# A change to a kernel

A Trainium2 kernel in raw Bass. Each change is traced through the code before it is run; then its result is given, and at the end why.

## The inputs

From the reference program:

~~~python
D_MODEL = 1024
BATCH = 1
SEQ = 256
DEPTH = 2
CHUNK = 64
N_A = DEPTH // 2
N_B = DEPTH - N_A
N_DENSE = (DEPTH + 1) // 2
N_MOE = DEPTH // 2
CONV_WIDTH = 31
HEAD_DIM = 64
N_HEADS = D_MODEL // HEAD_DIM
N_KV_HEADS = 4
GROUP = N_HEADS // N_KV_HEADS
WINDOW_CHUNKS = 2
NUM_BUCKETS = 32
MAX_DISTANCE = 128
D_FF = 2816
N_EXPERTS = 8
TOP_K = 2
D_FF_EXPERT = 3584
EPS = 1e-6
kernel_name = "yoco_conformer_swa_sink_moe"
_drawn_inputs = setup_inputs
def setup_inputs(seed: int = 0) -> dict:
    key = jax.random.key(seed)
    ks = jax.random.split(key, 32)
    f32 = jnp.float32
    def nrm(k, shape, fan_in):
        return jax.random.normal(k, shape, f32) * (fan_in ** -0.5)
    def gain(k, shape):
        return jnp.ones(shape, f32) + 0.01 * jax.random.normal(k, shape, f32)
    def small(k, shape, scale=0.01):
        return scale * jax.random.normal(k, shape, f32)
    D = D_MODEL
    return {
        "x": jax.random.normal(ks[0], (BATCH, SEQ, D), f32),
        "norm_mix_g": gain(ks[1], (DEPTH, D)),
        "norm_ffn_g": gain(ks[2], (DEPTH, D)),
        "conv_pw1_w": nrm(ks[3], (N_A, D, 2 * D), D),
        "conv_pw1_b": small(ks[4], (N_A, 2 * D)),
        "conv_dw_w": nrm(ks[5], (N_A, CONV_WIDTH, D), CONV_WIDTH),
        "conv_dw_b": small(ks[6], (N_A, D)),
        "conv_ln_g": gain(ks[7], (N_A, D)),
        "conv_ln_b": small(ks[8], (N_A, D)),
        "conv_pw2_w": nrm(ks[9], (N_A, D, D), D),
        "conv_pw2_b": small(ks[10], (N_A, D)),
        "kv_norm_g": gain(ks[11], (D,)),
        "w_k": nrm(ks[12], (D, N_KV_HEADS * HEAD_DIM), D),
        "w_v": nrm(ks[13], (D, N_KV_HEADS * HEAD_DIM), D),
        "w_q": nrm(ks[14], (N_B, D, N_HEADS * HEAD_DIM), D),
        "attn_sinks": small(ks[15], (N_B, N_HEADS), 0.5),
        "w_o": nrm(ks[16], (N_B, N_HEADS * HEAD_DIM, D), N_HEADS * HEAD_DIM),
        "rel_bias": small(ks[17], (NUM_BUCKETS, N_HEADS), 0.5),
        "ffd_w_gate": nrm(ks[18], (N_DENSE, D, D_FF), D),
        "ffd_w_up": nrm(ks[19], (N_DENSE, D, D_FF), D),
        "ffd_w_down": nrm(ks[20], (N_DENSE, D_FF, D), D_FF),
        "moe_router_w": nrm(ks[21], (N_MOE, D, N_EXPERTS), D),
        "moe_router_b": small(ks[22], (N_MOE, N_EXPERTS)),
        "moe_w_gate": nrm(ks[23], (N_MOE, N_EXPERTS, D, D_FF_EXPERT), D),
        "moe_w_up": nrm(ks[24], (N_MOE, N_EXPERTS, D, D_FF_EXPERT), D),
        "moe_w_down": nrm(ks[25], (N_MOE, N_EXPERTS, D_FF_EXPERT, D), D_FF_EXPERT),
        "final_norm_g": gain(ks[26], (D,)),
    }
def setup_inputs(seed=0):
    import zlib
    import numpy as np
    out = dict(_drawn_inputs(seed))
    spreads = {}
    factors = {'kv_norm_g': 8.0,
     'attn_sinks': 64.0,
     'final_norm_g': 31.468,
     'conv_ln_b': 2.895,
     'moe_router_b': 8.0}
    for name, (base, spread) in spreads.items():
        noise = np.random.default_rng([zlib.crc32(name.encode()), seed]).standard_normal(out[name].shape)
        drawn = base * np.exp(spread * noise) if base else spread * noise
        out[name] = __import__('jax').numpy.asarray(drawn.astype(out[name].dtype))
    for name, factor in factors.items():
        out[name] = (out[name] * factor).astype(out[name].dtype)
    return out
~~~

## The kernel

This version passes the check below. Parts that the changes do not touch are left out, as marked.

~~~python
import math
from contextlib import ExitStack
import numpy as np
import concourse.bass as bass
from concourse import mybir
P = 128
S = 256
D = 1024
TT = S // P
DC = D // P
HALF = 512
CONV = 31
CHUNK = 64
# ... lines 14 to 21 left out
EB = F_EXP // HALF
# ... lines 23 to 34 left out
U_MOE = U_O + O_UNITS
# ... lines 36 to 60 left out
def expert_units():
# ... lines 62 to 65 left out
    return [(kind, b, part) for kind, b in order for part in range(2)]
# ... lines 67 to 76 left out
def trunk(nc, x, norm_mix_g, norm_ffn_g, conv_pw1_w, conv_pw1_b, conv_dw_w, conv_dw_b, conv_ln_g,
# ... lines 78 to 81 left out
    with ctx:
        def sb(name, shape, dt=F32):
            return ctx.enter_context(nc.sbuf_tensor(name, shape, dt))
        def sem(name):
            return ctx.enter_context(nc.semaphore(name))
# ... lines 87 to 93 left out
        hnl = sb("hnl", [P, TT, D], F32R)
        yh = sb("yh", [P, D], F32R)
        yl = sb("yl", [P, D], F32R)
        pick = sb("pick", [P, TT, P], F32R)
        placeT = sb("placeT", [P, S], F32R)
        gate_slot = sb("gate_slot", [P, 1])
        xg_rows = sb("xg_rows", [P, D])
# ... lines 101 to 104 left out
        gB = sb("gB", [P, D])
        rw = sb("rw", [P, DC, E])
        nsinks = sb("nsinks", [P, HEADS])
        X = sb("X", [P, TT, D])
# ... lines 109 to 118 left out
        rstd = sb("rstd", [P, 5, TT])
        mhalf = sb("mhalf", [P, TT])
        eps = sb("eps", [P, 1])
        warm = sb("warm", [P, 2])
        small = sb("small", [P, 236])
        tab = sb("tab", [P, 64], I32)
        PB = [ctx.enter_context(nc.psum_tensor(f"bank{b}", [P, HALF], F32)) for b in range(8)]
        scratch = nc.dram_tensor("bias_scratch", [HEADS, CHUNK, DELTAS], F32).ap()
        hT = R1[:, :].rearrange("p (k s) -> p k s", k=DC)
        hTh, hTl = (part[:, CHUNK:].rearrange("p (k s) -> p k s", k=DC) for part in (high, low))
# ... lines 129 to 156 left out
        xgh = low[:, CHUNK:CHUNK + D].rearrange("p (k s) -> p k s", k=DC)
        xgl = low[:, CHUNK + D:CHUNK + 2 * D].rearrange("p (k s) -> p k s", k=DC)
        hn = prob[:, :, :, :, :].rearrange("p b t h k -> p b (t h k)")
        hnh = high[:, CHUNK:CHUNK + TT * D].rearrange("p (t d) -> p t d", t=TT)
        hrT = R2[:, 0:2048].rearrange("p (k s) -> p k s", k=DC)
        act = R3[:, 0:512]
        pickg = R3[:, 1280:1536].rearrange("p (t s) -> p t s", t=TT)
        iota = R3[:, 2816:3072]
# ... lines 165 to 171 left out
        logit, best, first, second = by_tile(0), by_tile(16), by_tile(32), by_tile(48)
        bestf, mask, rankm, comb = by_tile(64), by_tile(80), by_tile(96), by_tile(112)
        gap, gexp, g1, g2 = col(128, 2), col(130, 2), col(132, 2), col(134, 2)
# ... lines 175 to 225 left out
        k_evicted = sem("k_evicted")
        v_evicted = sem("v_evicted")
        kv_pads = sem("kv_pads")
        router_in = sem("router_in")
        scores_done = sem("scores_done")
        biased = sem("biased")
        nmax_ready = sem("nmax_ready")
        exp_done = sem("exp_done")
        rden_ready = sem("rden_ready")
        prob_ready = sem("prob_ready")
        pT_done = sem("pT_done")
        pT_act = sem("pT_act")
        pv_done = sem("pv_done")
        o_ready = sem("o_ready")
        hn_ready = sem("hn_ready")
        hnh_ready = sem("hnh_ready")
        hnl_ready = sem("hnl_ready")
        hrT_done = sem("hrT_done")
        hrT_act = sem("hrT_act")
        hrT_dve = sem("hrT_dve")
        logits_done = sem("logits_done")
        dgap = sem("gap_ready")
# ... lines 248 to 253 stand in the diff
        rows_ready = sem("rows_ready")
        gathered = sem("gathered")
        xgh_ready = sem("xgh_ready")
        xgl_ready = sem("xgl_ready")
        gates_ready = sem("gates_ready")
        counts_done = sem("counts_done")
        rwg_ready = sem("rwg_ready")
        nsinks_ready = sem("nsinks_ready")
        bias_cut = sem("bias_cut")
        q_high = sem("q_high")
        q_low = sem("q_low")
        q_ready = sem("q_ready")
        h_high = sem("h_high")
        h_low = sem("h_low")
        facth_ready = sem("facth_ready")
        factl_ready = sem("factl_ready")
        oh_ready = sem("oh_ready")
        wh_ready = sem("wh_ready")
        wl_ready = sem("wl_ready")
        halves_used = sem("halves_used")
        ath_ready = sem("ath_ready")
        place_done = sem("place_done")
# ... lines 276 to 297 left out
        dense_at = {u: U_FFD + n for n, u in enumerate(dense_units())}
        expert_at = {u: U_MOE + n for n, u in enumerate(expert_units())}
# ... lines 300 to 321 left out
        def _(sp):
# ... lines 323 to 332 left out
            for j in range(4):
                load(U_PW1 + 2 * j, pw1[:, :, 256 * j:256 * j + 256], 8)
                load(U_PW1 + 2 * j + 1, pw1[:, :, D + 256 * j:D + 256 * j + 256], 8)
# ... lines 336 to 346 left out
            for n, (kind, i) in enumerate(dense_units()):
# ... lines 348 to 364 left out
            def load_pass(i, e):
                for u, (kind, b, part) in enumerate(expert_units()):
                    n = U_MOE + u
                    split_done(sp, n - RING, 1, i)
                    if kind == "d":
                        dst = slot(n).rearrange("p (k f) -> p k f", k=2)
                        src = md[bass.ds(e, 1), :, 4 * b + 2 * part:4 * b + 2 * part + 2, :]
                    else:
                        dst = slot(n).rearrange("p (k f) -> p k f", k=4)
                        src = (mg if kind == "g" else mu)[bass.ds(e, 1), :, 4 * part:4 * part + 4,
                                                          HALF * b:HALF * (b + 1)]
# ... lines 376 to 387 left out
            for t in range(TT):
                for half in range(2):
                    cols = slice(half * HALF, (half + 1) * HALF)
# ... lines 391 to 394 left out
        def _(pool):
            pool.memset(ident[:, :], 0.0).then_inc(consts, 1)
            pool.memset(ones[:, :], 1.0 / D).then_inc(consts, 1)
            pool.memset(mhalf[:, :], -0.5).then_inc(consts, 1)
            pool.memset(eps[:, :], EPS).then_inc(consts, 1)
# ... lines 400 to 403 left out
            def root(n, t):
                pool.wait_ge(ms_ready, TT * n + t + 1)
                pool.tensor_tensor(rstd[:, n, t:t + 1], ms[:, n, t:t + 1], mhalf[:, t:t + 1],
# ... lines 407 to 425 left out
            pool.iota(iota_i, pattern=[[1, S]], base=0, channel_multiplier=0).then_inc(consts, 1)
# ... lines 427 to 435 left out
                              ap=[[DELTAS - 1, CHUNK], [CHUNK * DELTAS, GROUP], [1, BAND]])
                for r in range(2):
                    for t in range(TT):
                        pool.dma_start(bias[64 * r:64 * r + 64, g % 2, t, :, :], src).then_inc(bias_in[g], 16)
            def cut_bias(g):
                pool.wait_ge(bias_in[g], 64)
                pool.memset(bias[0:64, g % 2, 0, :, 0:CHUNK], -1e30).then_inc(bias_cut, 1)
            load_bias(0)
            load_bias(1)
            cut_bias(0)
            cut_bias(1)
            for g in range(KV_HEADS):
                pool.wait_ge(rden_ready, g + 1)
                for t in range(TT):
                    pool.tensor_tensor(prob[:, g % 2, t], prob[:, g % 2, t],
                                       spread(softm[:, g, 5, t, :].rearrange("p (h a) -> p h a", a=1), 2, BAND),
                                       ALU.mult).then_inc(prob_ready, 1)
                if g < 2:
                    pool.wait_ge(biased, 2 * g + 2)
                    load_bias(g + 2)
                    cut_bias(g + 2)
            for t in range(TT):
# ... lines 458 to 463 stand in the diff
        def _(sa):
            vectors = [(CV_MIX0, norm_mix_g.rearrange("l (k p) -> (l k) p", p=P)),
                       (CV_FFN0, norm_ffn_g.rearrange("l (k p) -> (l k) p", p=P)),
                       (CV_KV, kv_norm_g.rearrange("(k p) -> k p", p=P)),
                       (CV_PW1B, conv_pw1_b.rearrange("l (k p) -> (l k) p", p=P)),
                       (CV_DWB, conv_dw_b.rearrange("l (k p) -> (l k) p", p=P)),
                       (CV_LNG, conv_ln_g.rearrange("l (k p) -> (l k) p", p=P)),
                       (CV_LNB, conv_ln_b.rearrange("l (k p) -> (l k) p", p=P))]
            for r, src in vectors:
                sa.dma_start(cvrows[r:r + src.shape[0], :], src).then_inc(params_in, 16)
            def norm_square(n, t, junk):
                if n == 0:
                    sa.wait_ge(x_in[t], 16)
                else:
                    sa.wait_ge(x_upd, 4 * (n - 1) + 2 * (t + 1))
                sa.activation(junk[:, t * D:(t + 1) * D], X[:, t, :], ACT.Square,
                              accum_out=ss[:, n, t:t + 1]).then_inc(squares, 1)
            def norm_squares(n, junk):
                for t in range(TT):
                    norm_square(n, t, junk)
            def norm_out(n, dst, gain):
                for k in (0, 1, 4, 5):
# ... lines 486 to 490 left out
            tap_list = list(enumerate(matrix_taps()))
# ... lines 492 to 520 left out
            sa.activation(warm[:, 0:1], eps[:, 0:1], ACT.Sqrt).then_inc(tables, 1)
            for t in range(TT):
                for part, (lo, hi) in enumerate(((0, DVE_CHUNKS), (DVE_CHUNKS, DC))):
                    sa.wait_ge(vc_ready, 2 * t + part + 1)
                    sa.activation(tokens(sq[:, lo:hi, :], t), tokens(vA if part == 0 else vB, t),
                                  ACT.Square).then_inc(sq_ready, 1)
            for t in range(TT):
                sa.wait_ge(var_done, t + 1)
                sa.activation(ln_std[:, t * P:(t + 1) * P], PB[3 - t][:, 0:P], ACT.Sqrt,
                              bias=eps[:, 0:1]).then_inc(std_ready, 1)
            sa.activation(warm[:, 1:2], eps[:, 0:1], ACT.Silu).then_inc(tables, 1)
            for t in range(TT):
                for c in range(DC):
                    sa.wait_ge(vn_ready, 2 * t + (1 if c < DVE_CHUNKS else 2))
                    sa.activation(tokens(sq[:, c, :], t), tokens(v_chunk(c), t), ACT.Silu,
# ... lines 536 to 557 left out
            for i in range(FB):
# ... lines 559 to 561 left out
                sa.activation(fsil[:, i % 2, :], PB[4][:, :], ACT.Silu).then_inc(fsil_ready, 1)
# ... lines 563 to 605 left out
            exps(0)
            queries(2)
            high_parts(U_O)
            exps(1)
            queries(3)
            probs_T(0)
            high_parts(U_O + 1)
            probs_T(1)
            exps(2)
            exps(3)
            probs_T(2)
            high_parts(U_O + 2)
            probs_T(3)
            high_parts(U_O + 3)
            high_parts(expert_at["g", 0, 0])
            def router_in_T(t):
                sa.wait_ge(hrT_done, t + 1)
                sa.copy(tokens(hrT[:, 0:4, :], t), PB[4 + 2 * t][:, :].rearrange("p (k s) -> p k s", k=4))\
                    .then_inc(hrT_act, 1)
            def token_high(t):
                sa.wait_ge(hn_ready, t + 1)
                sa.wait_ge(rstd_ready, 3 * TT + t + 1)
# ... lines 628 to 643 stand in the diff
                    sa.wait_ge(gathered, 2 * i + q + 1)
                    sa.copy(xgh[:, 4 * q:4 * q + 4, :], PB[5 + q][:, :].rearrange("p (k s) -> p k s", k=4))\
                        .then_inc(xgh_ready, 1)
            def split_high(i, kind, b):
                for part in range(2):
                    high_parts(expert_at[kind, b, part], i)
            def silu(i, b):
                product_done(sa, expert_at["g", b, 1], i)
                sa.activation(act, PB[0][:, :], ACT.Silu).then_inc(sil_ready, 1)
            def act_high(i, b):
# ... lines 654 to 659 stand in the diff
                split_high(i, "u", 1)
                act_high(i, 0)
                silu(i, 1)
                split_high(i, "d", 0)
                sa.wait_ge(place_done, i + 1)
                sa.copy(placeT[:, :], PB[7][:, 0:S]).then_inc(place_ready, 1)
                sa.copy(gate_slot[:, :], PB[7][:, S:S + 1]).then_inc(place_ready, 1)
                for b in range(2, EB):
                    split_high(i, "g", b)
                    split_high(i, "u", b)
                    act_high(i, b - 1)
                    silu(i, b)
                    split_high(i, "d", b - 1)
                high_parts(expert_at["d", EB - 1, 0], i)
                act_high(i, EB - 1)
                take_rows(i + 1)
                high_parts(expert_at["d", EB - 1, 1], i)
                take_xg(i + 1)
                if not last:
                    split_high(i + 1, "g", 0)
                product_done(sa, expert_at["d", EB - 1, 1], i)
                sa.wait_ge(place_ready, 2 * i + 2)
# ... lines 682 to 688 stand in the diff
            final = sa.value_load(tab[0:1, 33:34], min_val=E - 1, max_val=MAX_PASSES - 1)
            with sa.Fori(0, final) as i:
                expert_pass(i, False)
            with sa.Fori(final, passes) as i:
                expert_pass(i, True)
            for t in range(TT):
                sa.wait_ge(x_final, t + 1)
                sa.activation(R1[:, t * D:(t + 1) * D], X[:, t, :], ACT.Square,
                              accum_out=ss[:, 4, t:t + 1]).then_inc(squares, 1)
        @block.tensor
        def _(pe):
            used = [0]
            def consume(ins):
                used[0] += 1
                ins.then_inc(units_used, 1)
            def keep_busy(bank, n):
                for _ in range(n):
                    pe.matmul(PB[bank][:, 0:P], ident[:, :], ident[:, :], start=True, stop=True)
            pe.wait_ge(consts, 6)
            keep_busy(1, 17)
            pe.wait_ge(params_in, 16 * 7)
            pe.transpose(PB[0][:, 0:CV_ROWS], cvrows, ident[0:CV_ROWS, 0:CV_ROWS]).then_inc(cv_T, 1)
            def norm_T(n):
# ... lines 712 to 754 left out
            for m, (c, w) in enumerate(matrix_taps()):
# ... lines 756 to 765 left out
            keep_busy(1, 10)
# ... lines 767 to 772 left out
            keep_busy(1, 10)
            for t in range(TT):
                for k in range(DC):
# ... lines 776 to 779 left out
                    for half in range(2):
                        mm = pe.matmul(x_bank(t, half)[:, :], tokens(sq[:, k, :], t),
                                       w[:, k % 2, half * HALF:(half + 1) * HALF], start=(k == 0),
# ... lines 783 to 787 left out
            keep_busy(7, 10)
            def three_passes(out_bank, a, b, start, stop, **kw):
                for n, (lhs, rhs) in enumerate(((a[0], b[0]), (a[1], b[0]), (a[0], b[1]))):
# ... lines 791 to 805 left out
            def row_product(n, banks, act_parts, first, last):
                order = [(h, t) for h in range(2) for t in range(TT)]
                if last:
                    order = [(h, t) for t in range(TT) for h in range(2)]
                for h, t in order:
                    if t == 0:
                        split_done(pe, n, h)
                    for half in range(2):
                        mm = three_passes(banks(t, half)[:, :],
                                          [a[:, h, t * P:(t + 1) * P] for a in act_parts],
                                          parts(n, h, slice(half * HALF, (half + 1) * HALF)),
                                          first and h == 0, last and h == 1)
                    if t == 1:
                        mm.then_inc(halves_used, 1)
                    elif last and h == 1:
# ... lines 821 to 912 left out
            values(1)
            scores(2)
            scores(3)
            out_product(0)
            out_product(1)
            values(2)
            values(3)
            out_product(2)
            out_product(3)
            for t in range(TT):
                pe.wait_ge(x_upd, B_X + 2 * (t + 1))
                for k in range(DC):
                    mm = pe.transpose(PB[4 + 2 * t + k // 4][:, k % 4 * P:(k % 4 + 1) * P], X[:, t, k * P:(k + 1) * P],
                                      ident[:, :])
                mm.then_inc(hrT_done, 1)
                if t == 0:
                    keep_busy(0, 3)
            pe.wait_ge(rwg_ready, 1)
            for t in range(TT):
                pe.wait_ge(hrT_act, t + 1)
                pe.wait_ge(hrT_dve, t + 1)
                for k in range(DC):
# ... lines 935 to 941 stand in the diff
            pe.matmul(PB[2][:, E:2 * E], tri, mask[:, 1, :], start=True, stop=False)
            pe.matmul(PB[2][:, E:2 * E], ones[:, :], mask[:, 0, :], start=False, stop=True).then_inc(rank_done, 1)
            pe.matmul(PB[3][:, 0:E], ones[:, :], mask[:, 0, :], start=True, stop=False)
            pe.matmul(PB[3][:, 0:E], ones[:, :], mask[:, 1, :], start=False, stop=True).then_inc(counts_done, 1)
            keep_busy(7, 4)
            def gather(i):
                pe.wait_ge(slots_ready, i + 1)
                for half in range(2):
                    for t in range(TT):
                        for n, part in enumerate((hnh, hnl)):
                            mm = pe.matmul(PB[5 + half][:, :], pick[:, t, :],
                                           part[:, t, half * HALF:(half + 1) * HALF],
                                           start=(t == 0 and n == 0), stop=(t == 1 and n == 1))
# ... lines 955 to 961 stand in the diff
                    mm.then_inc(gathered, 1)
            def expert_in(i, kind, b):
                bank = PB[0 if kind == "g" else 1]
                if b:
                    pe.wait_ge(sil_ready if kind == "g" else act_ready, i * EB + b)
                for part in range(2):
                    n = expert_at[kind, b, part]
                    if kind == "g" and b == 0:
                        pe.wait_ge(xgl_ready, 2 * i + (part + 1))
                    for h in range(2):
                        split_done(pe, n, h, i)
                        for q in range(2):
                            k = 4 * part + 2 * h + q
                            mm = three_passes(bank[:, :], (xgh[:, k, :], xgl[:, k, :]),
                                              parts(n, h, slice(q * HALF, (q + 1) * HALF)), k == 0, k == DC - 1)
                        mm.then_inc(halves_used, 1)
            def expert_out(i, b, parts_of=range(2)):
                pe.wait_ge(atl_ready, i * EB + (b + 1))
                for part in parts_of:
                    n = expert_at["d", b, part]
                    for h in range(2):
                        split_done(pe, n, h, i)
                        j = 2 * part + h
                        for half in range(2):
                            mm = three_passes(PB[3 + half][:, :], (ath[:, j, :], atl[:, j, :]),
                                              parts(n, h, slice(half * HALF, (half + 1) * HALF)),
# ... lines 988 to 994 left out
            def combine(i, t, banks=(5, 6)):
                for half in range(2):
# ... lines 997 to 1000 left out
                    for n, part in enumerate((yh, yl)):
                        mm = pe.matmul(PB[banks[half]][:, :], placeT[:, t * P:(t + 1) * P],
                                       part[:, half * HALF:(half + 1) * HALF], start=(n == 0), stop=(n == 1))
                    mm.then_inc(o_done, 1)
            def expert_pass(i, last):
                pe.wait_ge(gates_ready, i + 1)
                for t in range(TT):
                    pe.matmul(PB[7][:, S:S + 1], pickg[:, t, :], ones[:, 0:1], start=(t == 0), stop=(t == TT - 1))
                for t in range(TT):
                    mm = pe.transpose(PB[7][:, t * P:(t + 1) * P], pick[:, t, :].bitcast(F32), ident[:, :])
                mm.then_inc(place_done, 1)
                for b in range(1, EB):
                    expert_in(i, "g", b)
                    transpose_act(i, b - 1)
                    expert_in(i, "u", b)
                    expert_out(i, b - 1)
                transpose_act(i, EB - 1)
                gather(i + 1)
                expert_out(i, EB - 1, (0,))
                gather_T(i + 1)
                expert_out(i, EB - 1, (1,))
                if not last:
                    expert_in(i + 1, "g", 0)
                combine(i, 0)
                if not last:
                    expert_in(i + 1, "u", 0)
# ... lines 1027 to 1036 stand in the diff
            passes = pe.value_load(tab[0:1, 32:33], min_val=E, max_val=MAX_PASSES)
            final = pe.value_load(tab[0:1, 33:34], min_val=E - 1, max_val=MAX_PASSES - 1)
            with pe.Fori(0, final) as i:
                expert_pass(i, False)
            with pe.Fori(final, passes) as i:
                expert_pass(i, True)
            assert used[0] == U_FFD
        @block.vector
        def _(ve):
            chain = [0]
            def link(ins):
                chain[0] += 1
                ins.then_inc(dve, 1)
                ve.wait_ge(dve, chain[0])
            def mean_square(n, t):
                ve.wait_ge(squares, TT * n + t + 1)
                ve.tensor_scalar(ms[:, n, t:t + 1], ss[:, n, t:t + 1], 1.0 / D, EPS, ALU.mult, ALU.add)\
                    .then_inc(ms_ready, 1)
            def root_done(n, t):
                ve.wait_ge(rstd_ready, TT * n + t + 1)
            def scale_diag(n, t):
                root_done(n, t)
                ve.tensor_scalar(diag[:, t, :], ident[:, :], rstd[:, n, t:t + 1], None, ALU.mult)\
                    .then_inc(diag_ready, 1)
            def norm_out(n, dst, gain):
                for k in (2, 3, 6, 7):
                    ve.wait_ge(xT_done, 4 * n + k // 2 + 1)
                    ve.tensor_scalar(dst[:, k, :], xT_bank(k), cv[:, gain + k:gain + k + 1], None, ALU.mult)\
                        .then_inc(hT_dve, 1)
            def add_mix(n, t):
# ... lines 1067 to 1070 left out
                for half in range(2):
                    xs = X[:, t, half * HALF:(half + 1) * HALF]
                    ve.tensor_tensor(xs, x_bank(t, half)[:, :], xs, ALU.add).then_inc(x_upd, 1)
            mean_square(0, 0)
            mean_square(0, 1)
# ... lines 1076 to 1089 left out
            for t in range(TT):
                ve.tensor_tensor(X[:, t, :], X[:, t, :], pw2_bias, ALU.add).then_inc(x_biased, 1)
            ve.wait_ge(cv_ready, 2)
            def glu(c):
                ve.wait_ge(sig_ready, c + 1)
                ve.scalar_tensor_tensor(out=upad[:, c, CONV - 1:], in0=PB[c // 2 % 2][:, (c % 2) * S:(c % 2 + 1) * S],
                                        scalar=cv[:, CV_PW1B + c:CV_PW1B + c + 1], in1=sig[:, c % 2, :],
                                        op0=ALU.add, op1=ALU.mult).then_inc(glu_ready, 1)
            def conv_tap(c, w):
                v = v_chunk(c)
                if w == 0:
                    ins = ve.tensor_scalar(v, upad[:, c, 0:S], dw[:, c, 0:1], cv[:, CV_DWB + c:CV_DWB + c + 1],
                                           ALU.mult, ALU.add)
                else:
                    ins = ve.scalar_tensor_tensor(out=v, in0=upad[:, c, w:w + S], scalar=dw[:, c, w:w + 1], in1=v,
                                                  op0=ALU.mult, op1=ALU.add)
                return ins
# ... lines 1107 to 1111 left out
            for m, (c, w) in enumerate(vector_taps()):
# ... lines 1113 to 1120 left out
                ins = conv_tap(c, w)
                if w == CONV - 1:
                    ins.then_inc(v_dve, 1)
                else:
                    ins.then_inc(dve, 1)
# ... lines 1126 to 1134 left out
            for t in range(TT):
                ve.wait_ge(std_ready, t + 1)
                link(ve.reciprocal(tokens(ln_rstd, t), tokens(ln_std, t)))
                r = tokens(ln_rstd, t).rearrange("p (a s) -> p a s", a=1)
                ve.wait_ge(vc_ready, 2 * t + 2)
                ve.tensor_tensor(tokens(vA, t), tokens(vA, t), spread(r, 1, DVE_CHUNKS), ALU.mult)\
                    .then_inc(vn_ready, 1)
                ve.tensor_tensor(tokens(vB, t), tokens(vB, t), spread(r, 1, PE_CHUNKS), ALU.mult)\
                    .then_inc(vn_ready, 1)
            def low_parts(n, later=0):
                for h in range(2):
                    ve.wait_ge(wh_ready, later * PASS_HALVES + (half_no(n, h) + 1))
                    ve.tensor_tensor(wl[:, place(n, h), :], ring_half(n, h), wh[:, place(n, h), :].bitcast(F32),
                                     ALU.subtract).then_inc(wl_ready, 1)
            norm_parts = [0]
            def norm_low(high_part, low_part, gain):
                for k in range(DC):
# ... lines 1152 to 1154 left out
                    ve.scalar_tensor_tensor(out=low_part[:, k, :], in0=xT_bank(k), scalar=cv[:, gain + k:gain + k + 1],
                                            in1=high_part[:, k, :].bitcast(F32), op0=ALU.mult,
                                            op1=ALU.subtract).then_inc(h_low, 1)
            ve.wait_ge(router_in, 32)
            ve.tensor_tensor(rw[:, :, :], rw[:, :, :],
                             spread(cv[:, CV_FFN1:CV_FFN1 + DC].rearrange("p (k a) -> p k a", a=1), 2, E),
                             ALU.mult).then_inc(rwg_ready, 1)
            ve.wait_ge(late_in, 32)
            ve.tensor_scalar(nsinks[:, :], sinks[:, :], -1.0, None, ALU.mult).then_inc(nsinks_ready, 1)
            low_parts(dense_at["g", 0])
            low_parts(dense_at["u", 0])
            ve.wait_ge(x_biased, 2)
            for t in range(TT):
                add_mix(1, t)
                mean_square(1, t)
                scale_diag(1, t)
            norm_low(hTh, hTl, CV_FFN0)
            for i in range(FB):
                if i:
                    low_parts(dense_at["d", i - 1])
                else:
                    low_parts(dense_at["g", 1])
                product_done(ve, dense_at["u", i])
                ve.wait_ge(fsil_ready, i + 1)
                ve.tensor_tensor(fact[:, i % 2].rearrange("p j s -> p (j s)"), PB[5][:, :], fsil[:, i % 2, :],
                                 ALU.mult).then_inc(fact_ready, 1)
                if 0 < i < FB - 1:
                    low_parts(dense_at["g", i + 1])
# ... lines 1183 to 1185 left out
                if i + 1 < FB:
                    low_parts(dense_at["u", i + 1])
            low_parts(dense_at["d", FB - 1])
            low_parts(U_KV)
            for t in range(TT):
                add_mix(2, t)
                mean_square(2, t)
                scale_diag(2, t)
            norm_low(hTh, hTl, CV_KV)
            low_parts(U_KV + 1)
            for k in range(DC):
                if k % 2 == 0:
                    ve.wait_ge(q_high, k + 2)
                ve.scalar_tensor_tensor(out=ql[:, k, :], in0=xT_bank(k), scalar=cv[:, CV_MIX1 + k:CV_MIX1 + k + 1],
                                        in1=qh[:, k, :].bitcast(F32), op0=ALU.mult, op1=ALU.subtract)\
                    .then_inc(q_low, 1)
            low_parts(U_Q)
# ... lines 1203 to 1210 left out
            low_parts(U_Q + 1)
            low_parts(U_Q + 2)
# ... lines 1213 to 1215 left out
            link(ve.tensor_copy(iota, iota_i))
            link(ve.memset(tabf, 0.0))
            link(ve.tensor_copy(tabf[:, 0:E], iota[:, 0:E]))
            link(ve.memset(tabf[:, 16 + E:16 + MAX_PASSES], float(P)))
            def softmax_front(g):
# ... lines 1221 to 1225 left out
                for r in range(2):
                    ve.tensor_tensor(prob[:, g % 2, :, r::2, :],
                                     PB[own_bank(g) + r][:, :].rearrange("p (t h k) -> p t h k", t=TT, h=2),
                                     bias[:, g % 2, :, r::2, :], ALU.add).then_inc(biased, 1)
                ve.wait_ge(biased, 2 * g + 2)
                link(ve.tensor_reduce(softm[:, g, 0], prob[:, g % 2], AX.X, ALU.max))
                nsk = spread(nsinks[:, GROUP * g:GROUP * g + GROUP].rearrange("p (a h) -> p a h", a=1), 1, TT)
                sk = spread(sinks[:, GROUP * g:GROUP * g + GROUP].rearrange("p (a h) -> p a h", a=1), 1, TT)
                ve.scalar_tensor_tensor(out=softm[:, g, 1], in0=softm[:, g, 0], scalar=-1.0, in1=nsk, op0=ALU.mult,
                                        op1=ALU.min).then_inc(nmax_ready, 1)
                ve.wait_ge(nmax_ready, 2 * g + 1)
                ve.tensor_tensor(softm[:, g, 2], softm[:, g, 1], sk, ALU.add).then_inc(nmax_ready, 1)
            def softmax_sum(g):
                ve.wait_ge(exp_done, g + 1)
                link(ve.tensor_tensor(softm[:, g, 3], softm[:, g, 3], softm[:, g, 4], ALU.add))
                ve.reciprocal(softm[:, g, 5], softm[:, g, 3]).then_inc(rden_ready, 1)
            def heads_out(g):
                ve.wait_ge(pv_done, g + 1)
                o = PB[own_bank(g)][:, :].rearrange("p (t j q) -> p t j q", t=TT, j=2)
                hi = hTh[:, 2 * g:2 * g + 2, :].rearrange("p j (t q) -> p t j q", t=TT)
                lo = hTl[:, 2 * g:2 * g + 2, :].rearrange("p j (t q) -> p t j q", t=TT)
                ve.tensor_copy(hi, o).then_inc(oh_ready, 1)
                ve.wait_ge(oh_ready, g + 1)
                ve.tensor_tensor(lo, o, hi.bitcast(F32), ALU.subtract).then_inc(o_ready, 1)
            softmax_front(0)
            low_parts(U_Q + 3)
            softmax_sum(0)
            softmax_front(1)
            low_parts(U_O)
            softmax_sum(1)
            heads_out(0)
            heads_out(1)
            low_parts(U_O + 1)
            softmax_front(2)
            softmax_front(3)
            softmax_sum(2)
            softmax_sum(3)
            heads_out(2)
            low_parts(U_O + 2)
            heads_out(3)
            low_parts(U_O + 3)
            low_parts(expert_at["g", 0, 0])
            add_mix(3, 0)
            mean_square(3, 0)
            add_mix(3, 1)
            def router_in_T(t):
# ... lines 1272 to 1281 stand in the diff
                ve.wait_ge(logits_done, t + 1)
                link(ve.scalar_tensor_tensor(out=logit[:, t, :], in0=PB[t][:, 0:E], scalar=rstd[:, 3, t:t + 1],
                                             in1=rb[:, :], op0=ALU.mult, op1=ALU.add))
                link(ve.max(best[:, t, :], logit[:, t, :]))
                link(ve.max_index(best_i[:, t, :], best[:, t, :], logit[:, t, :]))
                link(ve.tensor_copy(bestf[:, t, :], best_i[:, t, :]))
# ... lines 1288 to 1302 stand in the diff
                                         scalar=1.0, in1=mask, op0=ALU.add, op1=ALU.mult))
            link(ve.tensor_scalar(rankm, rankm, -1.0, None, ALU.add))
# ... lines 1305 to 1325 stand in the diff
                                           ALU.is_equal)
                ins.then_inc(slots_ready, 1)
                for t in range(TT):
                    ins = ve.tensor_scalar(pickg[:, t, :], iota[:, bass.ds(r0, P)], rankm[:, t, bass.ds(e, 1)],
                                           comb[:, t, bass.ds(e, 1)], ALU.is_equal, ALU.mult)
                ins.then_inc(gates_ready, 1)
            def slots(i):
                e = ve.value_load(tab[0:1, bass.ds(i, 1)], min_val=0, max_val=E - 1)
                r0 = ve.value_load(tab[0:1, bass.ds(i + 16, 1)], min_val=0, max_val=P)
                pick_slots(e, r0)
            def take_xg(i):
                for q in range(2):
                    ve.wait_ge(xgh_ready, 2 * i + q + 1)
                    ve.tensor_tensor(xgl[:, 4 * q:4 * q + 4, :], PB[5 + q][:, :].rearrange("p (k s) -> p k s", k=4),
                                     xgh[:, 4 * q:4 * q + 4, :].bitcast(F32), ALU.subtract).then_inc(xgl_ready, 1)
# ... lines 1341 to 1346 stand in the diff
            for j in range(MAX_PASSES - E):
                link(ve.scalar_tensor_tensor(out=best[:, 0, :], in0=cum, scalar=float(j + 1), in1=wide,
                                             op0=ALU.is_equal, op1=ALU.mult, accum_out=tabf[:, E + j:E + j + 1]))
# ... lines 1350 to 1359 stand in the diff
            passes = ve.value_load(tab[0:1, 32:33], min_val=E, max_val=MAX_PASSES)
            def act_low(i, b):
                ve.wait_ge(ath_ready, i * EB + (b + 1))
                ve.tensor_tensor(atl[:, :, :], PB[2][:, :].rearrange("p (j s) -> p j s", j=4),
                                 ath[:, :, :].bitcast(F32), ALU.subtract).then_inc(atl_ready, 1)
            def gate_up(i, b):
                ve.wait_ge(sil_ready, i * EB + (b + 1))
                product_done(ve, expert_at["u", b, 1], i)
                ve.tensor_tensor(act, PB[1][:, :], act, ALU.mult).then_inc(act_ready, 1)
            def add_share(i, t, banks=(5, 6)):
                for half in range(2):
                    ve.wait_ge(o_done, i * 4 + (2 * t + half + 1))
                    xs = X[:, t, half * HALF:(half + 1) * HALF]
                    ve.tensor_tensor(xs, PB[banks[half]][:, :], xs, ALU.add).then_inc(o_added, 1)
            def expert_pass(i, last):
                gate_up(i, 0)
                split_low(i, "u", 1)
                act_low(i, 0)
                split_low(i, "d", 0)
                gate_up(i, 1)
                for b in range(2, EB):
                    split_low(i, "g", b)
# ... lines 1382 to 1388 left out
                low_parts(expert_at["d", EB - 1, 0], i)
                act_low(i, EB - 1)
                low_parts(expert_at["d", EB - 1, 1], i)
                take_xg(i + 1)
                if not last:
                    split_low(i + 1, "g", 0)
                for half in range(2):
                    cols = slice(half * HALF, (half + 1) * HALF)
                    ve.wait_ge(y_high, 2 * i + (half + 1))
                    ve.scalar_tensor_tensor(out=yl[:, cols], in0=PB[3 + half][:, :], scalar=gate_slot[:, 0:1],
                                            in1=yh[:, cols].bitcast(F32), op0=ALU.mult,
                                            op1=ALU.subtract).then_inc(y_low, 1)
                if not last:
                    split_low(i + 1, "u", 0)
                add_share(i, 0)
                if last:
# ... lines 1405 to 1417 left out
            def final_scale(t, half):
                cols = slice(half * HALF, (half + 1) * HALF)
                root_done(4, t)
                ve.scalar_tensor_tensor(out=X[:, t, cols], in0=X[:, t, cols], scalar=rstd[:, 4, t:t + 1],
                                        in1=gF[:, cols], op0=ALU.mult, op1=ALU.mult).then_inc(final_ready, 1)
            ve.wait_ge(gf_in, 16)
            mean_square(4, 0)
            final_scale(0, 0)
            mean_square(4, 1)
# ... lines 1427 to 1433 left out
    half, exact = BUCKETS // 2, BUCKETS // 4
# ... lines 1435 to 1444 left out
def kernel(**inputs):
# ... lines 1446 to 1452 left out
    out = nc.dram_tensor("out", (1, S, D), F32, kind="ExternalOutput").ap()
# ... lines 1454 to 1456 left out
~~~

## The check

Each version is built for the chip and then run in the instruction-level simulator with its race detector on. The run must end, and the outputs must be finite and agree with the reference within bounds. A version can fail by a data race, a semaphore race, a deadlock, NaN or inf, wrong values, a read of memory that it has not written, or a refusal by the build. The simulator fills memory that was never written with NaN and refuses most reads of bytes that still belong to an earlier tile. The race detector takes semaphore waits and drains, with what follows from them, as order. Queue order serves between TensorE's matmuls and transposes, except in the row-tile case below; on another engine it does not order a compute instruction's write after an earlier compute instruction's read, whatever the distance. It also counts as data races, when nothing orders them, two engines on one PSUM bank and 32-partition quadrant, reads included; two matmuls from different row tiles of one tiling mode into one bank and quadrant; and two Pool instructions in which different Q7 cores both read or both write the same 16 partitions, the cores being counted from each operand's start partition. A wait on an engine's compute instruction covers its earlier compute instructions. Most reads of SBUF or PSUM bytes last written under another tensor's name are refused, padding included.

## Change 1, to the kernel above

~~~diff
--- before.py
+++ after.py
@@ -248,6 +248,8 @@
         egap = sem("gap_exp")
         mask_ready = sem("mask_ready")
         rank_done = sem("rank_done")
+        gate_step = sem("gate_step")
+        gains_ready = sem("gains_ready")
         table_ready = sem("table_ready")
         slots_ready = sem("slots_ready")
         rows_done = sem("rows_done")
@@ -458,6 +460,20 @@
                 pool.wait_ge(x_upd, B_X + 2 * (t + 1))
                 pool.tensor_tensor(hn[:, t, :], X[:, t, :], gB[:, :], ALU.mult).then_inc(hn_ready, 1)
                 root(3, t)
+            pool.wait_ge(gains_ready, 1)
+            pool.wait_ge(slots_ready, 1)
+            def step(ins, n):
+                ins.then_inc(gate_step, 1)
+                pool.wait_ge(gate_step, n)
+            for t in range(TT):
+                pool.tensor_scalar(first[:, t, :], first[:, t, :], g1[:, t:t + 1], None, ALU.mult)
+                ins = pool.tensor_scalar(second[:, t, :], second[:, t, :], g2[:, t:t + 1], None, ALU.mult)
+            step(ins, 1)
+            step(pool.tensor_tensor(comb, first, second, ALU.add), 2)
+            for t in range(TT):
+                ins = pool.tensor_scalar(pickg[:, t, :], iota[:, 0:P], rankm[:, t, 0:1], comb[:, t, 0:1],
+                                         ALU.is_equal, ALU.mult)
+            ins.then_inc(gates_ready, 1)
             for t in range(TT):
                 root(4, t)
         @block.scalar
@@ -628,16 +644,16 @@
                 sa.mul(hnh[:, t, :], hn[:, t, :], rstd[:, 3, t:t + 1]).then_inc(hnh_ready, 1)
             norm_square(3, 0, R1)
             router_in_T(0)
+            token_high(0)
+            router_in_T(1)
             norm_square(3, 1, R1)
-            router_in_T(1)
-            token_high(0)
+            token_high(1)
             high_parts(expert_at["g", 0, 1])
-            token_high(1)
             sa.wait_ge(dgap, 1)
             sa.activation(gexp, gap, ACT.Exp).then_inc(egap, 1)
             def take_rows(i):
                 for half in range(2):
-                    sa.wait_ge(rows_done, 2 * i + half + 1)
+                    sa.wait_ge(rows_done, 2 * (i - 1) + half + 1)
                     sa.copy(xg_rows[:, half * HALF:(half + 1) * HALF], PB[5 + half][:, :]).then_inc(rows_ready, 1)
             def take_xg(i):
                 for q in range(2):
@@ -654,6 +670,7 @@
                 sa.wait_ge(actT_done, i * EB + (b + 1))
                 sa.copy(ath[:, :, :], PB[2][:, :].rearrange("p (j s) -> p j s", j=4)).then_inc(ath_ready, 1)
             def expert_pass(i, last):
+                sa.activation(warm[:, 1:2], eps[:, 0:1], ACT.Silu)
                 split_high(i, "u", 0)
                 silu(i, 0)
                 split_high(i, "g", 1)
@@ -682,7 +699,6 @@
                 for half in range(2):
                     sa.mul(yh[:, half * HALF:(half + 1) * HALF], PB[3 + half][:, :], gate_slot[:, 0:1])\
                         .then_inc(y_high, 1)
-            take_rows(0)
             take_xg(0)
             sa.wait_ge(table_ready, 1)
             passes = sa.value_load(tab[0:1, 32:33], min_val=E, max_val=MAX_PASSES)
@@ -935,7 +951,7 @@
                     mm = pe.matmul(PB[t][:, 0:E], hrT[:, k, t * P:(t + 1) * P], rw[:, k, :],
                                    start=(k == 0), stop=(k == DC - 1))
                 mm.then_inc(logits_done, 1)
-            keep_busy(3, 11)
+            keep_busy(3, 5)
             pe.wait_ge(mask_ready, 1)
             pe.wait_ge(consts, 10)
             pe.matmul(PB[2][:, 0:E], tri, mask[:, 0, :], start=True, stop=True)
@@ -955,7 +971,7 @@
                     mm.then_inc(rows_done, 1)
             def gather_T(i):
                 for q in range(2):
-                    pe.wait_ge(rows_ready, 2 * i + q + 1)
+                    pe.wait_ge(rows_ready, 2 * (i - 1) + q + 1)
                     for k in range(4):
                         ch = (4 * q + k) * P
                         mm = pe.transpose(PB[5 + q][:, k * P:(k + 1) * P], xg_rows[:, ch:ch + P], ident[:, :])
@@ -1027,10 +1043,17 @@
                     combine(i, 1)
                 else:
                     combine(i, 1, (0, 1))
+            pe.wait_ge(slots_ready, 1)
             pe.wait_ge(hnh_ready, TT)
-            pe.wait_ge(hnl_ready, TT)
-            gather(0)
-            gather_T(0)
+            for q in range(2):
+                pe.wait_ge(hnl_ready, TT + q)
+                for k in range(4):
+                    ch = (4 * q + k) * P
+                    for n, part in enumerate((hnh, hnl)):
+                        for t in range(TT):
+                            mm = pe.matmul(PB[5 + q][:, k * P:(k + 1) * P], part[:, t, ch:ch + P], pick[:, t, :],
+                                           start=(n == 0 and t == 0), stop=(n == 1 and t == 1))
+                mm.then_inc(gathered, 1)
             expert_in(0, "g", 0)
             expert_in(0, "u", 0)
             pe.wait_ge(table_ready, 1)
@@ -1272,10 +1295,10 @@
                 ve.wait_ge(hrT_done, t + 1)
                 ve.tensor_copy(tokens(hrT[:, 4:8, :], t), PB[5 + 2 * t][:, :].rearrange("p (k s) -> p k s", k=4))\
                     .then_inc(hrT_dve, 1)
-            def token_low(t):
+            def token_low(t, lo=0, hi=D):
                 ve.wait_ge(hnh_ready, t + 1)
-                ve.scalar_tensor_tensor(out=hnl[:, t, :], in0=hn[:, t, :], scalar=rstd[:, 3, t:t + 1],
-                                        in1=hnh[:, t, :].bitcast(F32), op0=ALU.mult,
+                ve.scalar_tensor_tensor(out=hnl[:, t, lo:hi], in0=hn[:, t, lo:hi], scalar=rstd[:, 3, t:t + 1],
+                                        in1=hnh[:, t, lo:hi].bitcast(F32), op0=ALU.mult,
                                         op1=ALU.subtract).then_inc(hnl_ready, 1)
             def choose(t):
                 root_done(3, t)
@@ -1288,15 +1311,15 @@
                 link(ve.tensor_scalar(first[:, t, :], iota[:, 0:E], bestf[:, t, 0:1], None, ALU.is_equal))
                 link(ve.tensor_scalar(second[:, t, :], iota[:, 0:E], bestf[:, t, 1:2], None, ALU.is_equal))
             router_in_T(0)
-            mean_square(3, 1)
             router_in_T(1)
             token_low(0)
+            mean_square(3, 1)
             choose(0)
             choose(1)
             ve.tensor_tensor(mask, first, second, ALU.add).then_inc(mask_ready, 1)
             ve.tensor_tensor(gap.rearrange("p (t a) -> p t a", a=1), best[:, :, 1:2], best[:, :, 0:1], ALU.subtract)\
                 .then_inc(dgap, 1)
-            token_low(1)
+            token_low(1, 0, HALF)
             ve.wait_ge(mask_ready, 1)
             ve.wait_ge(rank_done, 1)
             link(ve.scalar_tensor_tensor(out=rankm, in0=PB[2][:, 0:2 * E].rearrange("p (t e) -> p t e", t=TT),
@@ -1305,21 +1328,12 @@
             for t in range(TT):
                 ins = ve.tensor_scalar(pick[:, t, :], iota[:, 0:P], rankm[:, t, 0:1], None, ALU.is_equal)
             ins.then_inc(slots_ready, 1)
+            token_low(1, HALF, D)
+            ve.wait_ge(egap, 1)
+            link(ve.tensor_scalar(g2, gexp, 1.0, None, ALU.add))
+            link(ve.reciprocal(g1, g2))
+            ve.tensor_tensor(g2, gexp, g1, ALU.mult).then_inc(gains_ready, 1)
             ve.wait_ge(counts_done, 1)
-            ve.wait_ge(dgap, 1)
-            def first_gates():
-                ve.wait_ge(egap, 1)
-                link(ve.tensor_scalar(g2, gexp, 1.0, None, ALU.add))
-                link(ve.reciprocal(g1, g2))
-                link(ve.tensor_tensor(g2, gexp, g1, ALU.mult))
-                for t in range(TT):
-                    link(ve.tensor_scalar(first[:, t, :], first[:, t, :], g1[:, t:t + 1], None, ALU.mult))
-                    link(ve.scalar_tensor_tensor(out=comb[:, t, :], in0=second[:, t, :], scalar=g2[:, t:t + 1],
-                                                 in1=first[:, t, :], op0=ALU.mult, op1=ALU.add))
-                for t in range(TT):
-                    ins = ve.tensor_scalar(pickg[:, t, :], iota[:, 0:P], rankm[:, t, 0:1], comb[:, t, 0:1],
-                                           ALU.is_equal, ALU.mult)
-                ins.then_inc(gates_ready, 1)
             def pick_slots(e, r0):
                 for t in range(TT):
                     ins = ve.tensor_scalar(pick[:, t, :], iota[:, bass.ds(r0, P)], rankm[:, t, bass.ds(e, 1)], None,
@@ -1341,6 +1355,9 @@
             def split_low(i, kind, b):
                 for part in range(2):
                     low_parts(expert_at[kind, b, part], i)
+            take_xg(0)
+            low_parts(expert_at["g", 0, 1])
+            low_parts(expert_at["u", 0, 0])
             link(ve.tensor_scalar(over, PB[3][:, 0:E], float(P), None, ALU.is_gt))
             link(ve.tensor_tensor_scan(cum, ones[:, 0:E], over, 0.0, ALU.mult, ALU.add))
             link(ve.tensor_tensor(wide, over, iota[:, 0:E], ALU.mult))
@@ -1350,10 +1367,6 @@
             link(ve.tensor_scalar(tabf[:, 32:33], cum[:, E - 1:E], float(E), None, ALU.add))
             link(ve.tensor_scalar(tabf[:, 33:34], cum[:, E - 1:E], float(E - 1), None, ALU.add))
             ve.tensor_copy(tab[:, 0:36], tabf).then_inc(table_ready, 1)
-            take_xg(0)
-            low_parts(expert_at["g", 0, 1])
-            low_parts(expert_at["u", 0, 0])
-            first_gates()
             low_parts(expert_at["u", 0, 1])
             split_low(0, "g", 1)
             ve.wait_ge(table_ready, 1)
~~~

### Trace

1. Hunks in order.
- Semaphores `gate_step` and `gains_ready` are added.
- Pool, after `root(3, t)`: gate arithmetic on `first`, `second`, `comb` and `pickg`, ending in `gates_ready` +1.
- ScalarE prelude: `token_high` and `norm_square(3, 1)` are reordered. `take_rows` counts from `2 * (i - 1)`.
- ScalarE `expert_pass`: a Silu into `warm[:, 1:2]` is added.
- ScalarE: `take_rows(0)` is removed.
- PE: `keep_busy(3, 11)` becomes 5. `gather_T` waits `rows_ready` at `2 * (i - 1) + q + 1`.
- PE: `gather(0)` and `gather_T(0)` become direct matmuls into PB5 and PB6.
- VectorE: `token_low` takes a column range and token tile 1 is done in two halves. `mean_square(3, 1)` moves after `token_low(0)`.
- VectorE: gains come earlier, and `first_gates` and the `dgap` wait go.
- VectorE: `take_xg(0)`, `low_parts(expert_at["g", 0, 1])` and `low_parts(expert_at["u", 0, 0])` move above the table computation.

2. Pool gates. Are the inputs ordered? `first` and `second` come from VectorE links in `choose`. Their last VectorE reader is the mask add, which VectorE itself waits on (`ve.wait_ge(mask_ready, 1)`) before `slots_ready`. Pool waits `slots_ready` 1 and `gains_ready` 1, so `rankm`, `iota`, `g1` and `g2` are all complete. The two scalings per tile are in place, each on its own columns. `step(ins, 1)` waits on the last one, which covers the earlier ones. The add into `comb` gets `step(..., 2)` before `pickg` reads it. All operands are SBUF starting at partition 0, so each Q7 core keeps its own partitions, and no PSUM operand is given to Pool.

3. Can `gates_ready` be met by two sources? Its first increment is Pool's; later ones come from VectorE in `pick_slots`. PE needs `gates_ready` 1 before `place_done` 1. The lines where VectorE calls `slots(i + 1)` are left out, so the wait before its first overwrite of `pick` is not visible. Nothing printed shows a fault there.

4. ScalarE prelude, n = 3. `norm_square(3, 0)` raises `squares` to 7, VectorE's `mean_square(3, 0)` raises `ms_ready` to 7, and Pool's `root(3, 0)` raises `rstd_ready` to 7. `token_high(0)` waits 3*2+0+1 = 7, so it passes. VectorE's `token_low(0)` then has `hnh_ready` 1. ScalarE continues with `router_in_T(1)` and `norm_square(3, 1)`, giving `squares` 8. VectorE's `mean_square(3, 1)` passes, Pool's `root(3, 1)` gives 8, and `token_high(1)` passes. Pool writes `hn` for tile 1 before its `root(3, 1)` wait, so `hn_ready` 2 does not depend on it. No cycle arises.

5. Half-column residuals. `hnl_ready` goes 1 (tile 0), 2 (tile 1, columns 0 to 511), 3 (columns 512 to 1023). PE waits `TT + q`, that is 2 and 3. With q = 0, `ch` runs 0, 128, 256, 384; with q = 1 it runs 512 to 896. Each read lies inside what is ready.

6. Direct gather. `part[:, t, ch:ch + P]` is stationary and `pick[:, t, :]` moving, so the result is channels by slots, the layout `take_xg` expects. There are four accumulation groups per bank. Does a later `start` destroy an earlier one? The Trainium skill's PSUM page says that the first-matmul flag clears written bits over the bank, not data; each group has closed before the next opens, so its sums stand. The old readers of PB5 and PB6 (VectorE and ScalarE in `router_in_T`) were awaited through `hrT_dve` and `hrT_act`. `gathered` reaches 1 and 2, as `take_xg(0)` wants.

7. Row counters. The first `gather(1)` raises `rows_done` to 1 and 2. `take_rows(1)` waits 2*0+half+1 = 1, 2. `gather_T(1)` waits `rows_ready` 1, 2. In pass 3, `take_rows(4)` waits 7 and 8 after four gathers of two increments. The counts agree.

8. ScalarE Silu to `warm[:, 1:2]`. `eps` was written long before. Between passes, ScalarE waits on PE products that themselves depend on later ScalarE work, so repeated writes are ordered.

9. VectorE's gains. `ve.wait_ge(egap, 1)` needs ScalarE's exp, which waits `dgap`, already issued by VectorE. ScalarE first runs `high_parts(expert_at["g", 0, 1])`, whose body is left out, but it stood before the exp in the earlier version too. The `egap` wait also implies `dgap`, so the removed self-wait loses no order for the later writes to `best[:, 0, :]`.

10. The moved block on VectorE now reads: `take_xg(0)`, `low_parts(expert_at["g", 0, 1])`, `low_parts(expert_at["u", 0, 0])`, then `over`, `cum`, `wide`, and at last `ve.tensor_copy(tab[:, 0:36], tabf).then_inc(table_ready, 1)`. Does any of the moved waits depend on `table_ready`?

`take_xg(0)` waits `xgh_ready` 1 and 2. ScalarE's `take_xg(0)` stands before its `sa.wait_ge(table_ready, 1)` and needs only `gathered`. It passes.

`low_parts(expert_at["g", 0, 1])` waits `wh_ready` for that unit. ScalarE called `high_parts(expert_at["g", 0, 1])` before the exp. It passes.

`low_parts(expert_at["u", 0, 0])` runs `ve.wait_ge(wh_ready, later * PASS_HALVES + (half_no(n, h) + 1))` with n the unit of ("u", 0, 0). Who makes that high part? The prelude on ScalarE prints only `high_parts(expert_at["g", 0, 0])` and `high_parts(expert_at["g", 0, 1])`. The unit ("u", 0, 0) comes from `split_high(i, "u", 0)`, the second line of `expert_pass`. That call sits inside `sa.Fori`, after `take_xg(0)`, `sa.wait_ge(table_ready, 1)` and the value loads of `passes` and `final`.

11. Following it. ScalarE stands at `table_ready` >= 1 with the counter at 0. The sole increment shown is VectorE's table copy. VectorE stands at `wh_ready` for ("u", 0, 0), half 0, in front of that copy in its own in-order stream. Each waits for the other. Could another engine release either? PE finishes `expert_in(0, "g", 0)` and then stops in `expert_in(0, "u", 0)` on `split_done` for the same unit, and its own `table_ready` wait lies beyond. Pool's remaining work is `root(4, t)`, which waits for the final squares. Neither raises `wh_ready` nor `table_ready` in the printed lines. In the old order the table copy preceded these low parts, so ScalarE was free to enter the pass.

Can the count already be high enough? `half_no` numbers a half so that the wait means its `wh` is written. VectorE reads `wh[:, place(n, h), :]` right after, so a wait satisfied by the ("g", 0, 1) halves would guard nothing. Its body is left out, but only that meaning fits.

12. Remaining places. `keep_busy(3, 5)` only shortens filler on PB3, ahead of the counts matmul on the same queue. `low_parts(expert_at["u", 0, 1])` still follows the table.

13. Weighing. The gates, counters, gather and residual split close on their waits. The moved `low_parts(expert_at["u", 0, 0])` makes a two-engine cycle through `wh_ready` and `table_ready` that holds on every schedule, and no certain earlier race was found. The run is forecast to hang before the first expert pass.

Verdict before the run: it deadlocks (chance of passing: 4 in 100).

### Result

The version deadlocked.

~~~text
DeadlockException: Deadlock detected!
simulate(): machine quiescent with 54 timeline(s) still parked — deadlock:
  core 0 I-1606: parked on SemWait { wait: SyncWait { sync_type: semaphore, id: 185, ant_name: Some("table_ready"), wait_mode: sem_ge_imm, wait_value: Some(1), wait_reg: None }, receive_overhead_ns: 4 }
  core 0 I-180: parked on SemWait { wait: SyncWait { sync_type: semaphore, id: 206, ant_name: Some("wl_ready"), wait_mode: sem_ge_imm, wait_value: Some(92), wait_reg: None }, receive_overhead_ns: 0 }
  core 0 I-5228: parked on SemWait { wait: SyncWait { sync_type: semaphore, id: 206, ant_name: Some("wl_ready"), wait_mode: sem_ge_imm, wait_value: Some(91), wait_reg: None }, receive_overhead_ns: 29 }
~~~

## Trying a fix

Steps 10 and 11 found this cycle. I-1606 is parked on `table_ready` at 1. I-180 and I-5228 wait for `wl_ready` at 92 and 91, likely the halves of ("u", 0, 0). Three of 54 timelines are printed. Only `low_parts(expert_at["u", 0, 0])` must follow the table copy.

~~~diff
--- before.py
+++ after.py
@@ -1358,5 +1358,4 @@
             take_xg(0)
             low_parts(expert_at["g", 0, 1])
-            low_parts(expert_at["u", 0, 0])
             link(ve.tensor_scalar(over, PB[3][:, 0:E], float(P), None, ALU.is_gt))
             link(ve.tensor_tensor_scan(cum, ones[:, 0:E], over, 0.0, ALU.mult, ALU.add))
@@ -1368,4 +1367,5 @@
             link(ve.tensor_scalar(tabf[:, 33:34], cum[:, E - 1:E], float(E - 1), None, ALU.add))
             ve.tensor_copy(tab[:, 0:36], tabf).then_inc(table_ready, 1)
+            low_parts(expert_at["u", 0, 0])
             low_parts(expert_at["u", 0, 1])
             split_low(0, "g", 1)
~~~

The table copy then needs only `counts_done`, `take_xg(0)` and the ("g", 0, 1) halves, all supplied before ScalarE's `table_ready` wait, so ScalarE can enter the pass and make the ("u", 0, 0) high parts. The order of low parts and every count stay the same. What remains is a fault hidden behind the hang: VectorE's later reads of Pool's `comb`, and the two sources of `gates_ready`, rest on waits in left-out lines. A pass is likely. Chance of passing: 83 in 100.

The patched version passed the check.

The run confirms that the cycle is gone and that no fault behind it shows in the check; the patched version was not run on a chip. It cures the fault, but gives up the early start of one unit's low parts. "must follow the table copy" is too strong: those high parts could perhaps be made before ScalarE's table wait instead, with the call in `expert_pass` rearranged to match. That was not run, and the body of `high_parts` is left out. "needs only" omits `ve.wait_ge(egap, 1)`.

## Why change 1 failed

The deciding rule comes from the code: a wait cannot pass if its only increment stands behind another wait that cannot pass until this one has. Before the change the table copy preceded these low parts, so ScalarE could enter `expert_pass`. A chip would hang too; the Trainium skill's page on debugging hangs lists unsatisfiable semaphore waits as a cause.

The trace in hindsight. Step 10 decided it, by asking who makes the ("u", 0, 0) high halves, and step 11 closed the cycle. Step 11 checked PE and Pool but passed over SP, which likely is also parked. The printed messages show no wait on `wh_ready`, so VectorE's place in the cycle rests on the code and on the patch that passed.

Steps 3, 9 and 11 leaned on left-out lines: the `slots(i + 1)` call, the body of `high_parts`, and `half_no`. The result supports the reading of `half_no`. The patched version keeps the Pool gates, the direct gather, the row counters, the split residual and the Silu into `warm` of step 8, so those doubts are settled for the check.

To carry over. When a consumer's work is moved ahead of a semaphore increment on its own engine, find where each producer it waits on is issued, and check that this producer does not stand, directly or through a chain of waits, behind that same increment.
